# A change to a kernel

A Trainium2 kernel in raw Bass for eight cores. Each change is traced through the code before it is run; then its result is given, and at the end why.

## The inputs

From the reference program:

~~~python
D_MODEL = 2048
BATCH = 1
SEQ = 8192
DEPTH = 1
DEC_BATCH = 128
DEC_SEQ = 8
PAST_LEN = 8192
HEAD_DIM = 64
N_Q_HEADS = 16
N_KV_HEADS = 4
GROUP = N_Q_HEADS // N_KV_HEADS
ATTN_WIDTH = N_Q_HEADS * HEAD_DIM
KV_WIDTH = N_KV_HEADS * HEAD_DIM
WINDOW = 128
BLOCK = 128
CONV_CH = D_MODEL // 2
CONV_WIDTH = 31
D_FF = 256 * (-(-8 * D_MODEL // (3 * 256)))
ROPE_THETA = 10000.0
LN_EPS = 1e-5
ALPHA = (2 * DEPTH) ** 0.25
BETA = (8 * DEPTH) ** -0.25
ATTN_SCALE = HEAD_DIM ** -0.5
NEG = -1e30
N_IN = ATTN_WIDTH + 2 * KV_WIDTH + 2 * CONV_CH + 2 * D_MODEL
SPLITS = tuple(np.cumsum([ATTN_WIDTH, KV_WIDTH, KV_WIDTH, CONV_CH, CONV_CH, D_MODEL]).tolist())
def setup_inputs(seed: int = 0) -> dict:
    key = jax.random.key(seed)
    ks = jax.random.split(key, 26)
    nbuf = min(WINDOW, PAST_LEN)
    f32 = jnp.float32
    def nrm(k, shape, scale):
        return jax.random.normal(k, shape, f32) * scale
    return {
        "x_prompt": nrm(ks[0], (BATCH, SEQ, D_MODEL), 1.0),
        "x_sample": nrm(ks[1], (DEC_BATCH, DEC_SEQ, D_MODEL), 1.0),
        "c_prompt": nrm(ks[2], (BATCH, D_MODEL), 1.0),
        "c_sample": nrm(ks[3], (DEC_BATCH, D_MODEL), 1.0),
        "cache_k_win": nrm(ks[4], (DEPTH, DEC_BATCH, nbuf, N_KV_HEADS, HEAD_DIM), 1.0),
        "cache_v_win": nrm(ks[5], (DEPTH, DEC_BATCH, nbuf, N_KV_HEADS, HEAD_DIM), 1.0),
        "state_conv": nrm(ks[6], (DEPTH, DEC_BATCH, CONV_WIDTH - 1, CONV_CH), 0.5),
        "w_ada": nrm(ks[7], (DEPTH, D_MODEL, 6 * D_MODEL), 0.5 * D_MODEL ** -0.5),
        "b_ada": nrm(ks[8], (DEPTH, 6 * D_MODEL), 0.1),
        "w_in": nrm(ks[9], (DEPTH, D_MODEL, N_IN), D_MODEL ** -0.5),
        "attn_sinks": nrm(ks[10], (DEPTH, N_Q_HEADS), 0.5),
        "w_dw": nrm(ks[11], (DEPTH, CONV_WIDTH, CONV_CH), CONV_WIDTH ** -0.5),
        "b_dw": nrm(ks[12], (DEPTH, CONV_CH), 0.01),
        "cn_gain": 1.0 + nrm(ks[13], (DEPTH, CONV_CH), 0.01),
        "cn_bias": nrm(ks[14], (DEPTH, CONV_CH), 0.01),
        "w_br_attn": nrm(ks[15], (DEPTH, ATTN_WIDTH, D_MODEL), BETA * ATTN_WIDTH ** -0.5),
        "w_br_conv": nrm(ks[16], (DEPTH, CONV_CH, D_MODEL), BETA * CONV_CH ** -0.5),
        "w_out": nrm(ks[17], (DEPTH, D_MODEL, D_MODEL), BETA * D_MODEL ** -0.5),
        "ln1_gain": 1.0 + nrm(ks[18], (DEPTH, D_MODEL), 0.01),
        "ln1_bias": nrm(ks[19], (DEPTH, D_MODEL), 0.01),
        "w_ffn_gate": nrm(ks[20], (DEPTH, D_MODEL, D_FF), D_MODEL ** -0.5),
        "w_ffn_up": nrm(ks[21], (DEPTH, D_MODEL, D_FF), D_MODEL ** -0.5),
        "w_ffn_down": nrm(ks[22], (DEPTH, D_FF, D_MODEL), BETA * D_FF ** -0.5),
        "ln2_gain": 1.0 + nrm(ks[23], (DEPTH, D_MODEL), 0.01),
        "ln2_bias": nrm(ks[24], (DEPTH, D_MODEL), 0.01),
    }
~~~

## The kernel

This version passes the check below. Parts that the changes do not touch are left out, as marked.

~~~python
import numpy as np
from contextlib import ExitStack
import concourse.bass as bass
import concourse.mybir as mybir
from concourse.bass_utils import run_bass_kernel_spmd
F32 = mybir.dt.float32
BF16 = mybir.dt.bfloat16
AF = mybir.ActivationFunctionType
ALU = mybir.AluOpType
AX = mybir.AxisListType
D = 2048
NCORE = 8
# ... lines 13 to 19 left out
GCH = [(96, 512), (512, 896), (896, 1280)]
KCH = [(0, 512), (512, 896), (896, 1280)]
FT = [(0, 16), (16, 32), (32, 44)]
TILES = [8, 0, 1, 2, 3, 4, 5, 6, 7]
ALL = (0, 1, 2, 3, 4, 5, 6, 7)
ATT = [("s", n, 0) for n in range(4)] + [("p", b, i) for b in range(8) for i in range(4)]
NU = len(ATT)
def start_order():
# ... lines 28 to 37 stand in the diff
    steps = [late[2 * n:2 * n + 2] for n in range(4)]
    late = late[8:]
    mixed = []
    for k in range(24):
        mixed += [conv[2 * k], conv[2 * k + 1], late[k]]
    for n in range(32):
        steps.append(mixed[72 * n // 32:72 * (n + 1) // 32])
# ... lines 45 to 53 left out
def ffn_units(th):
    lo, hi = FT[th]
    if th > 0:
        return [(j, c) for j in range(lo, hi) for c in range(3)]
    return [(0, 0), (0, 1), "T7", (1, 0), (1, 1), "T8", (0, 2), (1, 2)] + [(j, c) for j in range(2, hi) for c in range(3)]
def ring_order():
    out = [("ada", v, b) for kind, v, b in [x for x in start_order() if x[0] == "ada"]]
    out += [("glu", i) for i in range(8)] + [("k",), ("v",)] + [("q", i) for i in range(4)]
    for step in PIECES:
        out += [p for p in step if p[0] == "ada"]
    for kind, j in gate_order():
        if kind == "gate":
# ... lines 66 to 74 left out
FIDX = {item: k for k, item in enumerate([x for th in range(3) for x in ffn_units(th) if x not in ("T7", "T8")])}
SLOT = {key: n for n, key in enumerate(ORDER)}
class Flag:
# ... lines 78 to 84 left out
    def note(self, key):
        self.at[key] = self.n
class Landed:
# ... lines 88 to 94 left out
    def note(self, key):
        self.at[key] = self.n
# ... lines 97 to 99 left out
    def wait_ge(self, flag, key):
        value = flag.at[key] if self.final else flag.at.get(key, 0)
        if value > self.seen.get(id(flag), 0):
            self.seen[id(flag)] = value
            self.e.wait_ge(flag.sem, value)
# ... lines 105 to 107 left out
    def go(self, ins, key=None):
        self.flag.up(ins, key)
    def step(self, ins, key=None):
        if self.flag.n > 0:
            ins._wait_ge(self.flag.sem, self.flag.n)
        self.flag.up(ins, key)
def emit(nc, at, bank, final):
    def din(name, shape):
        return nc.dram_tensor(name, list(shape), F32, kind="ExternalInput").ap()
    def dout(name, shape):
        return nc.dram_tensor(name, list(shape), F32, kind="ExternalOutput").ap()
    def dtmp(name, shape):
        return nc.dram_tensor(name, list(shape), F32, kind="Internal").ap()
# ... lines 121 to 157 left out
    with ExitStack() as st:
# ... lines 159 to 162 left out
        def place(name, shape, dt, off):
            return nc.alloc_sbuf_tensor_at(name, list(shape), dt, offset=off)
        pe_done, act_done, dve_done = flag("pe_done"), flag("act_done"), flag("dve_done")
# ... lines 166 to 173 left out
        gf_out = [landed(f"gf{i}_out") for i in range(2)]
# ... lines 175 to 182 left out
        UT = TAB + 3072
        QO = UT + 40960
        GLU = QO + 18432
        GS = GLU + 16896
# ... lines 187 to 191 left out
        TM = MO + 1280
        YO = UT + 126976
        RING = YO + 36864
# ... lines 195 to 204 left out
        mod1 = small("mod1", [128, 2, 16, 17])
# ... lines 206 to 211 left out
        flg = small("flg", [128, 1])
# ... lines 213 to 225 left out
        uT = place("uT", [128, 16, 1280], BF16, UT)
        qT = place("qT", [128, 8, 1152], BF16, QO)
        gluT = place("gluT", [128, 8, 1056], BF16, GLU)
        gs = place("gs", [128, 8, 608], BF16, GS)
# ... lines 230 to 239 left out
        mk = place("mk", [128, 2, 256], BF16, MO)
        msc = place("msc", [128, 128], BF16, MO + 1024)
        zt0 = [place(f"zt0{i}", [128, D], BF16, TM + 4096 * i) for i in range(2)]
        P = [place(f"P{i}", [128, 4, 256], BF16, TM + 2048 * i) for i in range(2)]
        PT = place("PT", [128, 4, 2, 128], BF16, TM + 4096)
        Ob = place("Ob", [128, 256], BF16, TM + 6144)
        sq = [place(f"sq{i}", [128, 384], F32, TM + 6656 + 1536 * i) for i in range(2)]
# ... lines 247 to 254 stand in the diff
        msn = place("msn", [128, 16, 128], BF16, YO + 32768)
        qs = place("qs", [128, 2, 16, 32], BF16, YO)
        Y = place("Y", [128, 8, 3, 384], F32, YO)
        convT = place("convT", [128, 8, 1152], BF16, GLU)
        sg = [place(f"sg{i}", [128, 2, 1152], BF16, GS + 1536 + 4608 * i) for i in range(3)]
        mergedT = place("mergedT", [128, 9, 16, 128], BF16, YO)
        LATE = GS + 1536 + 3 * 4608
# ... lines 262 to 266 left out
        XS = [place("XS0", [128, D], F32, LATE + 24576), place("XS1", [128, D], F32, QO), place("XS2", [128, D], F32, QO + 8192)]
# ... lines 268 to 273 left out
        duR = place("duR", [128, 4096], BF16, YO)
        gain2 = place("gain2", [128, D], F32, YO + 8192)
        bias2 = place("bias2", [128, D], F32, YO + 16384)
        junk = place("junk", [128, D], BF16, YO + 24576)
        ring = [place(f"ring{i}", [128, 4096], BF16, RING + 8192 * i) for i in range(NRING)]
        def pool_program(e):
            pool = Lane(e, None, final)
            def load(*key):
                n = SLOT[key]
                if n >= NRING:
                    pool.wait_ge(pe_done, ("ring", n - NRING))
                    pool.wait_ge(ring_in[n % NRING], n - NRING)
                kind = key[0]
                if kind == "ada":
                    src = wa[key[1] * 8 + key[2]]
                elif kind == "glu":
                    src = w1[key[1]]
                elif kind == "k":
                    src = w1[8]
                elif kind == "v":
                    src = w1[9]
                elif kind == "q":
                    src = w1[10 + key[1]]
                elif kind == "gate":
                    src = wgt[key[1]]
                elif kind == "brw":
                    src = wbr[key[1]]
                elif kind == "wo":
                    src = wo[key[1]]
                elif kind == "gu":
                    src = w4[key[1]]
                elif kind == "dn":
# ... lines 306 to 310 left out
            for key in ORDER:
                load(*key)
                if key == ("glu", 0):
# ... lines 314 to 316 left out
                if key == ("glu", 2):
                    cache_in.up(e.dma_start(out=kcT[:], in_=kcTd.rearrange("p (a s c) -> p a s c", a=2, s=16)))
                if key == ("glu", 4):
                    cache_in.up(e.dma_start(out=vcb[:], in_=vcd.rearrange("p (s c) -> p s c", c=256)), "all")
                if key == ("glu", 6):
                    state_in.up(e.dma_start(out=gs[:, :, 0:480], in_=stTd), "all")
                if key == ("gate", 9):
                    pool.wait_ge(act_done, ("convT", 2, 7))
                    for k in range(3):
                        wo_in[k].up(e.dma_start(out=woR[k][:], in_=wo[k]), "all")
                if key == ("brw", 7):
                    pool.wait_ge(pe_done, ("gate", 15))
                    for k in range(3, 5):
                        wo_in[k].up(e.dma_start(out=woR[k][:], in_=wo[k]), "all")
                if key == ("gu", 36):
                    pool.wait_ge(pe_done, ("down", 1))
                    dx_in.up(e.dma_start(out=dxR[:], in_=w5[16]), "all")
            pool.wait_ge(pe_done, ("gu", 43))
            du_in.up(e.dma_start(out=duR[:], in_=w5[21]), "all")
        def sp_program(e):
            sp = Lane(e, None, final)
# ... lines 338 to 343 stand in the diff
                xs_in[t % 2].up(e.dma_start(out=xs[t % 2][:], in_=xin[t]), t)
                if t == 1:
                    const_in.up(e.dma_start(out=flg[:], in_=flagd))
                    const_in.up(e.dma_start(out=wdwT[:], in_=wdwd.rearrange("p (i w) -> p i w", w=31)))
                    const_in.up(e.dma_start(out=cvT[:], in_=cvd.rearrange("p (i w) -> p i w", w=3)))
                    const_in.up(e.dma_start(out=sink[:], in_=sinkd.rearrange("p (i w) -> p i w", w=4)), "all")
            rope_in.up(e.dma_start(out=rcos[:], in_=ropec))
# ... lines 351 to 356 left out
            for i8 in range(8):
                sp.wait_ge(dve_done, ("gf", i8))
                gf_out[i8 % 2].up(e.dma_start(out=cnew[i8], in_=gf[i8 % 2][:, 226:384]), i8)
            sp.wait_ge(dve_done, "kf")
            kv_out.up(e.dma_start(out=knew, in_=kf[:]))
            sp.wait_ge(act_done, "vf")
            kv_out.up(e.dma_start(out=vnew, in_=vf[:]), "all")
            for k in range(NBSL, 16 + NBSL):
                sp.wait_ge(dve_done, ("row", k - NBSL))
                c0 = ((k - NBSL) % 8) * 256
                row_out[(k - NBSL) % 2].up(e.dma_start(out=modD[(k - NBSL) // 8, :, c0:c0 + 256], in_=rowsb[(k - NBSL) % 2][:]), k - NBSL)
                if k < 16:
                    sp.wait_ge(bsl_in[k % NBSL], k - NBSL)
                    bias_slice(k)
            for k in range(2):
                sp.wait_ge(row_out[k], 14 + k)
            sp.wait_ge(act_done, ("convT", 2, 7))
            xres_in[0].up(e.dma_start(out=XS[0][:], in_=xin[9]), 0)
            sp.wait_ge(pe_done, ("gate", 15))
# ... lines 376 to 379 left out
            sp.wait_ge(pe_done, ("br", 15))
# ... lines 381 to 383 left out
            for p in range(9):
                sp.wait_ge(dve_done, ("x1", p))
                x1_out[p % 3].up(e.dma_start(out=x1D[TILES[p]], in_=XS[p % 3][:]), p)
                if p + 3 < 9:
                    sp.wait_ge(act_done, ("z1", p))
                    sp.wait_ge(x1_out[p % 3], p)
                    xres_in[p % 3].up(e.dma_start(out=XS[p % 3][:], in_=xin[TILES[p + 3] + 1]), p + 3)
            sp.wait_ge(act_done, ("z1", 8))
            sp.wait_ge(pe_done, ("T1", 8))
            for k in range(3):
                sp.wait_ge(x1_out[k], 6 + k)
            sp.wait_ge(pe_done, ("gu", 4))
# ... lines 396 to 398 left out
            for t in range(9):
                sp.wait_ge(pe_done, ("gu", 5 + t))
                xr_in[t].up(e.dma_start(out=XR[:, t, :], in_=x1D[t]), "all")
            sp.wait_ge(pe_done, ("gu", 20))
# ... lines 403 to 405 left out
            sp.wait_ge(du_in, "all")
            lng2_in.up(e.dma_start(out=gain2[:], in_=lngb[2:3, :].broadcast_to([128, D])))
            lng2_in.up(e.dma_start(out=bias2[:], in_=lngb[3:4, :].broadcast_to([128, D])), "all")
            for t in range(9):
                sp.wait_ge(dve_done, ("y", t))
                y_out.up(e.dma_start(out=y_main[t], in_=XR[:, t, :]), "all")
            sp.wait_ge(y_out, "all")
            sp.wait_ge(copy_out, "all")
            sp.wait_ge(kv_out, "all")
            sp.wait_ge(gf_out[0], 6)
            sp.wait_ge(gf_out[1], 7)
        def pe_program(e):
            pe = Lane(e, pe_done, final)
            cursor, holder = {}, {}
            def take(u, among=ALL):
# ... lines 421 to 423 left out
                if b in holder:
                    for reader in (act_done, dve_done):
                        if ("free", holder[b]) in reader.at:
                            pe.wait_ge(reader, ("free", holder[b]))
# ... lines 428 to 434 left out
            def release(*key):
                pe_done.note(("ring", SLOT[key]))
            def group(out, pairs, u=None):
                for i, (lhsT, rhs) in enumerate(pairs):
                    ins = e.matmul(out, lhsT=lhsT, rhs=rhs, start=(i == 0), stop=(i == len(pairs) - 1))
                if u is not None:
                    pe_done.up(ins, u)
            def ada_cols(v, b, among):
                r = slot("ada", v, b)[:].rearrange("p (k c) -> p k c", c=256)
                u = ("ada", v, b)
                p = ps[take(u, among)]
                for jj in range(2):
                    for kc in range(16):
                        ins = e.matmul(p[:, jj * 32:jj * 32 + 17], lhsT=r[:, kc, jj * 128:(jj + 1) * 128], rhs=csT[:, kc, :], start=(kc == 0), stop=(kc == 15))
                pe_done.up(ins, u)
                release("ada", v, b)
            def ada_rows(v, b, among):
                r = slot("ada", v, b)[:].rearrange("p (k c) -> p k c", c=256)
                u = ("ada", v, b)
                p = ps[take(u, among)]
                group(p[0:17, 0:256], [(csT[:, kc, :], r[:, kc, :]) for kc in range(16)], u)
                release("ada", v, b)
            def turn(u, ztile):
                for half in range(2):
                    b = take((*u, half))
                    pv = ps[b][:].bitcast(BF16).rearrange("p (k c) -> p k c", c=128)
                    for k8 in range(8):
                        kc = half * 8 + k8
                        ins = e.transpose(out=pv[:, k8, :], in_=ztile[:, kc * 128:(kc + 1) * 128], identity=identb[:])
                    pe_done.up(ins, (*u, half))
# ... lines 465 to 491 stand in the diff
            for t in range(10):
                u = ("v", t)
                p = ps[take(u)]
                group(p[:, 0:256], [(uT[:, kc, t * 128:(t + 1) * 128], r[:, kc, :]) for kc in range(16)], u)
            release("v")
            for i in range(4):
                proj("q", i, CH, (0, 1))
                release("q", i)
            def scores(n):
                kind, b, i = ATT[n]
                p = [ps[take(("S", n, h), (0, 1, 2, 3))] for h in range(4)]
                if kind == "p":
# ... lines 504 to 522 left out
                pe_done.up(ins, ("S", n))
            def turn_p(n):
                u = ("PT", n)
                pv = ps[take(u, (4,))][:].bitcast(BF16).rearrange("p (h k q) -> p h k q", h=4, k=2)
                pe.wait_ge(act_done, ("exp", n))
# ... lines 528 to 530 left out
                pe_done.up(ins, u)
            def values(n):
                kind, b, i = ATT[n]
                u = ("O", n)
                p = ps[take(u, (5,))]
                pe.wait_ge(act_done, ("free", ("PT", n)))
                for h in range(4):
                    if kind == "p":
# ... lines 539 to 547 left out
                pe_done.up(ins, u)
            def turn_o(n):
                kind, b, i = ATT[n]
                u = ("OT", n)
                pv = ps[take(u, (5,))][:].bitcast(BF16)
                if kind == "p":
# ... lines 554 to 559 left out
                pe_done.up(ins, u)
            def conv(i8, c, h):
# ... lines 562 to 569 left out
                for w in range(16 * h, 31 if h else 16):
                    ins = e.matmul(p[:, 0:npc], lhsT=diag[:, w, :], rhs=gluT[:, i8, c0 + w:c0 + w + npc], start=(w == 0), stop=(w == 30),
                                   skip_group_check=True)
                    if c == 2:
                        ins = e.matmul(p[:, 256:384], lhsT=diag[:, w, :], rhs=gs[:, i8, w * 16:w * 16 + 128], start=False, stop=(w == 30),
                                       skip_group_check=True)
                pe_done.up(ins, (*u, h))
# ... lines 577 to 579 left out
            pe.wait_ge(act_done, ("v", 9))
            pe.wait_ge(dve_done, "qs")
            scores(0)
            for n in range(NU):
# ... lines 584 to 586 left out
                if n > 0:
                    pe.wait_ge(dve_done, ("free", ("O", n - 1)))
                    turn_o(n - 1)
                for kind, *a in PIECES[n]:
                    if kind == "conv":
# ... lines 592 to 597 left out
            pe.wait_ge(dve_done, ("free", ("O", NU - 1)))
            turn_o(NU - 1)
            for kind, j in gate_order():
                if kind == "gate":
                    r = slot("gate", j)[:].rearrange("p (k c) -> p k c", c=256)
                    for w in range(2):
                        for c, (lo, hi) in enumerate(CH):
                            u = ("gate", j, w, c)
                            group(ps[take(u)][:, 0:384], [(r[:, kc, w * 128:(w + 1) * 128], uT[:, kc, lo:hi]) for kc in range(16)], u)
                    release("gate", j)
                    pe_done.note(("gate", j))
                    if j == 0:
                        pe.wait_ge(dve_done, "sums")
                        for c in range(3):
                            for w, src in ((0, ysum), (1, ysq)):
                                u = ("stat", c, w)
                                p = ps[take(u)]
                                pe_done.up(e.matmul(p[:, 0:384], lhsT=onesf[:], rhs=src[:, c, :], start=True, stop=True), u)
                else:
                    r = slot("brw", j // 2)[:].rearrange("p (j k c) -> p j k c", j=2, c=128)
                    pe.wait_ge(dve_done, ("free", ("OT", NU - 1)))
                    for c in range(3):
                        for w, src in ((0, qT), (1, convT)):
                            if w == 1:
                                pe.wait_ge(act_done, ("convT", c, 7))
                            u = ("br", j, c, w)
                            group(ps[take(u)][:, 0:384], [(r[:, j % 2, w * 8 + kc, :], src[:, kc, c * 384:(c + 1) * 384]) for kc in range(8)], u)
                    release("brw", j // 2)
                    pe_done.note(("br", j))
            def turn_x1(p):
                pe.wait_ge(act_done, ("z1", p))
                turn(("T1", p), zt5[p % 2])
            for p, t in enumerate(TILES):
                for n in range(4):
# ... lines 632 to 634 left out
                    for kc in range(16):
                        k = 2 * n + kc // 8
# ... lines 637 to 641 left out
                        ins = e.matmul(pp[:], lhsT=mergedT[:, t, kc, :], rhs=r[:, (kc % 8) * 512:(kc % 8 + 1) * 512], start=(kc == 0), stop=(kc == 15))
                    pe_done.up(ins, u)
                    if n == 1 and p >= 2:
                        turn_x1(p - 2)
            for k in range(5, 8):
                release("wo", k)
            for th in range(3):
                lo, hi = FT[th]
                for item in ffn_units(th):
                    if item in ("T7", "T8"):
                        turn_x1(int(item[1]))
                        continue
                    j, c = item
                    r = slot("gu", j)[:].rearrange("p (w k c) -> p w k c", w=2, c=128)
                    for t in range(3 * c, 3 * c + 3):
                        pe.wait_ge(dve_done, ("uT2", t, 0))
                        pe.wait_ge(dve_done if t == 8 else act_done, ("uT2", t, 1))
                    for w in range(2):
                        u = ("gu", j, c, w)
                        group(ps[take(u)][:, 0:384].rearrange("p (t c) -> p t c", t=3),
                              [(r[:, w, kc, :], mergedT[:, 3 * c:3 * c + 3, kc, :]) for kc in range(16)], u)
                    release("gu", j)
                    pe_done.note(("gu", j))
                if th < 2:
                    for n in range(4):
                        ra, rb = slot("dn", th, n, 0), slot("dn", th, n, 1)
                        for t in range(9):
                            u = ("dn", th, n, t)
                            pe.wait_ge(dve_done, ("hT", hi - 1, t // 3))
                            group(ps[take(u)][:], [(hT[:, kc, t * 128:(t + 1) * 128], (ra if kc < 8 else rb)[:, (kc % 8) * 512:(kc % 8 + 1) * 512])
                                                   for kc in range(16)], u)
                        release("dn", th, n, 0)
                        release("dn", th, n, 1)
                    pe_done.note(("down", th))
                else:
                    def last(u, p, kcs, n, t):
                        for kc in kcs:
                            k = kc // 2
# ... lines 680 to 684 left out
                            c0 = (kc % 2) * 2048 + n * 512
                            ins = e.matmul(p[:], lhsT=hT[:, kc, t * 128:(t + 1) * 128], rhs=r[:, c0:c0 + 512], start=(kc == 0), stop=(kc == 11))
                        if kcs[-1] == 11:
                            pe_done.up(ins, u)
# ... lines 689 to 698 left out
        def act_program(e):
            act = Lane(e, act_done, final)
            def psum(u):
                act.wait_ge(pe_done, u)
                return ps[bank.get(u, 0)]
            act.wait_ge(const_in, "all")
            act.go(e.activation(out=csT[:].rearrange("p k c -> p (k c)"), in_=craw[:], func=AF.Silu), "silu")
            def z0(t):
                act.wait_ge(dve_done, ("aggr", t))
                act.go(e.activation(out=rstd0[:, t % 2:t % 2 + 1], in_=mv[:, 1:2], func=AF.Sqrt, bias=eps_t[:, 0:1], scale=1.0), ("root", t))
                act.wait_ge(dve_done, ("nmr", t))
# ... lines 710 to 734 stand in the diff
                if t >= 8:
                    act.go(e.activation(out=vf[:, t - 8, :], in_=p[:, 0:256], func=AF.Copy), "vf")
                act.go(e.activation(out=vb[:, t, :], in_=p[:, 0:256], func=AF.Copy), ("free", u))
                act_done.note(("v", t))
            def exps(n):
                m = n % 2
                act.wait_ge(dve_done, ("negm", n))
                for h in range(4):
                    p = ps[bank.get(("S", n, h), 0)]
                    act.go(e.activation(out=P[m][:, h, :], in_=p[:, 0:256], func=AF.Exp, bias=sx[:, m, 1, h:h + 1], scale=0.125,
                                        accum_out=sx[:, m, 3, h:h + 1]), ("free", ("S", n, h)))
                act_done.note(("exp", n))
                act.go(e.activation(out=sx[:, m, 4, :], in_=sx[:, m, 2, :], func=AF.Exp), ("esk", n))
            def conv(i8, c):
                k = 3 * i8 + c
                act.wait_ge(pe_done, ("conv", i8, c, 1))
                if k == 0:
                    act.wait_ge(gf_out[0], 6)
                    act.wait_ge(gf_out[1], 7)
                p = ps[bank.get(("conv", i8, c), 0)]
                act.go(e.activation(out=Y[:, i8, c, :], in_=p[:, 0:384], func=AF.Identity, bias=cvT[:, i8, 0:1], scale=1.0), ("free", ("conv", i8, c)))
# ... lines 756 to 760 left out
            for n in range(NU):
                u = ("PT", n)
                p = psum(u)
                act.go(e.activation(out=PT[:].rearrange("p h k q -> p (h k q)"), in_=p[:].bitcast(BF16), func=AF.Copy), ("free", u))
                for i8, c in later:
                    conv(i8, c)
                later = [(a[0], a[1]) for kind, *a in PIECES[n] if kind == "conv" and a[2] == 1]
# ... lines 768 to 771 left out
            def gate(j):
                for w in range(2):
                    for c in range(3):
# ... lines 775 to 777 left out
                        p = psum(u)
                        act.go(e.activation(out=sg[j % 3][:, w, c * 384:(c + 1) * 384], in_=p[:, 0:384], func=AF.Sigmoid), ("free", u))
            for kind, j in gate_order():
                if kind == "gate":
# ... lines 782 to 807 left out
            def turned1(p):
# ... lines 809 to 812 left out
                pv = psum(u)[:].bitcast(BF16).rearrange("p (k c) -> p k c", c=128)
                for k8 in range(8):
                    kc = 8 + k8
                    act.go(e.activation(out=mergedT[:, t, kc, :], in_=pv[:, k8, :], func=AF.Identity, bias=mod2[:, 0, kc, 0:1], scale=mod2[:, 1, kc, 0:1]), ("free", u))
                act_done.note(("uT2", t, 1))
# ... lines 818 to 824 left out
            for th in range(3):
                for item in ffn_units(th):
                    if item in ("T7", "T8"):
                        turned1(int(item[1]))
                        continue
                    u = ("gu", *item, 0)
                    k = FIDX[item]
# ... lines 832 to 836 left out
                    p = psum(u)
                    act.go(e.activation(out=(tA if k % 2 == 0 else tB)[:], in_=p[:, 0:384], func=AF.Silu), ("free", u))
# ... lines 839 to 843 left out
        def dve_program(e):
            dve = Lane(e, dve_done, final)
            def psum(u):
                dve.wait_ge(pe_done, u)
                return ps[bank.get(u, 0)]
# ... lines 849 to 851 left out
            dve.go(e.tensor_scalar(out=bT[:, 1, :], in0=bT[:, 1, :], scalar1=1.0, scalar2=None, op0=ALU.add))
            dve.go(e.tensor_scalar(out=bT[:, 3, :], in0=bT[:, 3, :], scalar1=1.0, scalar2=None, op0=ALU.add), "bT")
            dve.go(e.tensor_scalar(out=nsink[:], in0=sink[:], scalar1=-1.0, scalar2=None, op0=ALU.mult))
            def ada_cols(v, b):
                u = ("ada", v, b)
                dst, src = (mod1, v) if v < 2 else (mod2, v - 3)
                p = psum(u)
                dve.go(e.tensor_tensor(out=dst[:, src, 2 * b:2 * b + 2, :], in0=p[:, 0:64].rearrange("p (j c) -> p j c", j=2)[:, :, 0:17],
                                       in1=bT[:, 2 * (v > 1) + src, 2 * b:2 * b + 2].unsqueeze(2).to_broadcast([128, 2, 17]), op=ALU.add), ("free", u))
            def turned0(t):
                u = ("T0", t, 1)
                p = psum(u)
                dve.go(e.tensor_copy(out=uT[:, 8:16, t * 128:(t + 1) * 128], in_=p[:].bitcast(BF16).rearrange("p (k c) -> p k c", c=128)), ("free", u))
            def stat(t):
                dve.wait_ge(xs_in[t % 2], t)
                dve.fence()
                for c in range(4):
                    dve.go(e.bn_stats(out=stats[:, c, :], in_=xs[t % 2][:, c * 512:(c + 1) * 512]))
                dve.step(e.bn_aggr(out=mv[:], in_=stats[:]), ("aggr", t))
                dve.wait_ge(act_done, ("root", t))
# ... lines 872 to 911 stand in the diff
                ua, ub = (name, i, c, 0), (name, i, c, 1)
                pa = psum(ua)
                dve.step(e.tensor_tensor(out=rt[0][:, 0:n], in0=pa[:, 0:n], in1=rcos[:, lo:hi], op=ALU.mult))
                dve.go(e.tensor_tensor(out=rt[1][:, 0:n], in0=pa[:, 0:n], in1=rsin[:, lo:hi], op=ALU.mult), ("free", ua))
                pb = psum(ub)
                dve.go(e.tensor_tensor(out=rt[2][:, 0:n], in0=pb[:, 0:n], in1=rsin[:, lo:hi], op=ALU.mult))
                dve.go(e.tensor_tensor(out=rt[3][:, 0:n], in0=pb[:, 0:n], in1=rcos[:, lo:hi], op=ALU.mult), ("free", ub))
                dve.step(e.tensor_tensor(out=dst_a, in0=rt[0][:, 0:n], in1=rt[2][:, 0:n], op=ALU.subtract))
                dve.go(e.tensor_tensor(out=dst_b, in0=rt[3][:, 0:n], in1=rt[1][:, 0:n], op=ALU.add), ("rope", name, i, c))
                if fp:
                    dve.go(e.tensor_tensor(out=kf[:, 0, :], in0=rt[0][:, n - 256:n], in1=rt[2][:, n - 256:n], op=ALU.subtract))
                    dve.go(e.tensor_tensor(out=kf[:, 1, :], in0=rt[3][:, n - 256:n], in1=rt[1][:, n - 256:n], op=ALU.add), "kf")
            for c, (lo, hi) in enumerate(KCH):
                rope("k", None, c, lo, hi, kT[:, 0, lo:hi], kT[:, 1, lo:hi], c == 2)
            for i in range(4):
                for c, (lo, hi) in enumerate(CH):
                    rope("q", i, c, lo, hi, qT[:, 2 * i, lo - 128:hi - 128], qT[:, 2 * i + 1, lo - 128:hi - 128], False)
            dve.fence()
            for ab in range(2):
                dve.go(e.tensor_copy(out=qs[:, ab, :, :].rearrange("p s (i t) -> p i t s", i=4),
                                     in_=qT[:, :, 1024:1152].rearrange("p (i a) (t s) -> p a i t s", a=2, s=16)[:, ab, :, :, :]), "qs")
            def biggest(n):
                m = n % 2
                dve.wait_ge(pe_done, ("S", n))
# ... lines 936 to 939 left out
                if n >= 2:
                    dve.wait_ge(act_done, ("esk", n - 2))
                dve.step(e.scalar_tensor_tensor(out=sx[:, m, 1, :], in0=sx[:, m, 0, :], scalar=-0.125, in1=nsink[:, i, :], op0=ALU.mult, op1=ALU.min))
                dve.step(e.tensor_tensor(out=sx[:, m, 2, :], in0=sx[:, m, 1, :], in1=sink[:, i, :], op=ALU.add), ("negm", n))
            def recip(n):
                m = n % 2
                dve.wait_ge(act_done, ("esk", n))
                dve.step(e.tensor_tensor(out=sx[:, m, 3, :], in0=sx[:, m, 3, :], in1=sx[:, m, 4, :], op=ALU.add))
                dve.step(e.reciprocal(out=sx[:, m, 5, :], in_=sx[:, m, 3, :]))
            def norm(n):
                u = ("O", n)
                p = psum(u)
                dve.step(e.tensor_tensor(out=Ob[:].rearrange("p (h d) -> p h d", h=4), in0=p[:, 0:256].rearrange("p (h d) -> p h d", h=4),
                                         in1=sx[:, n % 2, 5, :].unsqueeze(2).to_broadcast([128, 4, 64]), op=ALU.mult), ("free", u))
            def turned_o(n):
                kind, b, i = ATT[n]
                u = ("OT", n)
                pv = psum(u)[:].bitcast(BF16)
                if kind == "p":
                    dve.go(e.tensor_copy(out=qT[:, 2 * i:2 * i + 2, b * 128:(b + 1) * 128], in_=pv[:, 0:256].rearrange("p (g q) -> p g q", g=2)), ("free", u))
                else:
                    dst = qT[:, :, 1024:1152].rearrange("p (i g) (t s) -> p g i t s", g=2, s=16)
                    src = pv[:, 0:512].rearrange("p (h g x i t) -> p h g x i t", h=4, g=2, x=2, i=4)
                    for h in range(4):
                        for x in range(2):
                            half = slice(64 * x, 64 * x + 64)
                            for g in range(2):
                                dve.go(e.tensor_copy(out=dst[half, g, :, :, 4 * b + h], in_=src[half, h, g, x, :, :]), ("free", u))
            def sums(i8, c):
                k = 3 * i8 + c
                dve.wait_ge(act_done, ("sq", k))
# ... lines 971 to 973 left out
                else:
                    dve.step(e.tensor_tensor(out=ysum[:, c, :], in0=ysum[:, c, :], in1=Y[:, i8, c, :], op=ALU.add))
                    dve.go(e.tensor_tensor(out=ysq[:, c, :], in0=ysq[:, c, :], in1=sq[k % 2][:], op=ALU.add), ("sum", k))
            def diagonal(i8, h):
                lo, hi = (0, 16) if h == 0 else (16, 31)
                if i8 > 0:
                    dve.wait_ge(pe_done, ("conv", i8 - 1, 2, h))
                dve.go(e.tensor_tensor(out=diag[:, lo:hi, :], in0=identb[:].unsqueeze(1).to_broadcast([128, hi - lo, 128]),
                                       in1=wdwT[:, i8, lo:hi].unsqueeze(2).to_broadcast([128, hi - lo, 128]), op=ALU.mult), ("diag", i8, h))
# ... lines 983 to 991 left out
            for n in range(NU):
# ... lines 993 to 1001 left out
                for kind, *a in PIECES[n]:
                    if kind == "ada" and a[0] in (2, 5):
                        u = ("ada", *a)
# ... lines 1005 to 1007 left out
                        p = psum(u)
                        dve.go(e.tensor_tensor(out=rowsb[rows % 2][:], in0=p[0:17, 0:256], in1=bsl[rows % NBSL][:], op=ALU.add), ("free", u))
                        dve_done.note(("row", rows))
                        rows += 1
                    elif kind == "ada":
                        ada_cols(*a)
                    elif kind == "conv":
# ... lines 1015 to 1024 left out
            dve_done.note("sums")
            turned_o(NU - 1)
            for c in range(3):
                pm = psum(("stat", c, 0))
                dve.step(e.tensor_copy(out=cm[:, c, :], in_=pm[:, 0:384]), ("free", ("stat", c, 0)))
                dve.step(e.tensor_tensor(out=cr[:, c, :], in0=cm[:, c, :], in1=cm[:, c, :], op=ALU.mult))
                pq = psum(("stat", c, 1))
                dve.step(e.tensor_tensor(out=cr[:, c, :], in0=pq[:, 0:384], in1=cr[:, c, :], op=ALU.subtract), ("free", ("stat", c, 1)))
                dve_done.note(("cvar", c))
            for c in range(3):
                dve.wait_ge(act_done, ("croot", c))
                dve.go(e.reciprocal(out=cr[:, c, :], in_=cr[:, c, :]))
                for i8 in range(8):
                    dve.step(e.tensor_tensor(out=Y[:, i8, c, :], in0=Y[:, i8, c, :], in1=cm[:, c, :], op=ALU.subtract))
                    dve.step(e.tensor_tensor(out=Y[:, i8, c, :], in0=Y[:, i8, c, :], in1=cr[:, c, :], op=ALU.mult), ("cnorm", c, i8))
            dve.wait_ge(act_done, ("convT", 2, 7))
            for j in range(16):
                for c in range(3):
                    ua, uc = ("br", j, c, 0), ("br", j, c, 1)
                    pa = psum(ua)
                    dve.wait_ge(act_done, ("free", ("gate", j, 1, c)))
                    dve.step(e.tensor_tensor(out=tA[:], in0=pa[:, 0:384], in1=sg[j % 3][:, 0, c * 384:(c + 1) * 384], op=ALU.mult), ("free", ua))
                    pc = psum(uc)
                    dve.go(e.tensor_tensor(out=tB[:], in0=pc[:, 0:384], in1=sg[j % 3][:, 1, c * 384:(c + 1) * 384], op=ALU.mult), ("free", uc))
                    dve.step(e.tensor_tensor(out=mergedT[:, 3 * c:3 * c + 3, j, :], in0=tA[:].rearrange("p (t c) -> p t c", t=3),
                                             in1=tB[:].rearrange("p (t c) -> p t c", t=3), op=ALU.add), ("merged", j, c))
            def resid(u, n, G, X, col, first, key):
                p = psum(u)
                cs = slice(n * 512, (n + 1) * 512)
                dve.step(e.tensor_tensor(out=tW[:], in0=p[:], in1=G[:, cs], op=ALU.mult), ("free", u))
# ... lines 1055 to 1068 left out
            def before1(p):
                pp = p % 2
                dve.wait_ge(act_done, ("var1", p))
# ... lines 1072 to 1075 left out
            def before2(p):
                pp = p % 2
                dve.wait_ge(act_done, ("var2", p))
                root(pp, 8)
                dve.step(e.tensor_tensor(out=ln[:, pp, 9:10], in0=ln[:, pp, 5:6], in1=ln[:, pp, 8:9], op=ALU.mult), ("nmr2", p))
            def turned1(p):
                t = TILES[p]
                for half in range(2 if t == 8 else 1):
                    u = ("T1", p, half)
                    pv = psum(u)[:].bitcast(BF16).rearrange("p (k c) -> p k c", c=128)
                    for k8 in range(8):
                        kc = half * 8 + k8
# ... lines 1088 to 1113 left out
            def mult(j, c):
                k = FIDX[(j, c)]
                u = ("gu", j, c, 1)
                dve.wait_ge(act_done, ("free", ("gu", j, c, 0)))
                p = psum(u)
                jj = j % 16
                dve.go(e.tensor_tensor(out=hT[:, jj, c * 384:(c + 1) * 384], in0=p[:, 0:384], in1=(tA if k % 2 == 0 else tB)[:], op=ALU.mult), ("free", u))
                dve_done.note(("hT*", k))
                dve_done.note(("hT", j, c))
            for th in range(3):
                lo, hi = FT[th]
# ... lines 1125 to 1129 left out
                if th < 2:
                    if th == 0:
                        dve.wait_ge(g2_in, "all")
                    for n in range(4):
                        cs = slice(n * 512, (n + 1) * 512)
# ... lines 1135 to 1139 left out
                            dve.step(e.tensor_tensor(out=tW[:], in0=p[:], in1=(g2s if t == 8 else g2p)[:, cs], op=ALU.mult), ("free", u))
# ... lines 1141 to 1145 left out
            def after(t):
                pp = t % 2
                dve.wait_ge(act_done, ("var3", t))
# ... lines 1149 to 1184 left out
def kernel(x_prompt, x_sample, c_prompt, c_sample, cache_k_win, cache_v_win, state_conv,
# ... lines 1186 to 1192 left out
    glu = [np.concatenate([1536 + np.arange(i * 128, (i + 1) * 128), 2560 + np.arange(i * 128, (i + 1) * 128)]) for i in range(8)]
# ... lines 1194 to 1267 left out
    return tuple(np.ascontiguousarray(a).astype(np.float32) for a in out)
~~~

## The check

Each version is built for the chip and then run in the instruction-level simulator with its race detector on. The run must end, and the outputs must be finite and agree with the reference within bounds. A version can fail by a data race, a semaphore race, a deadlock, NaN or inf, wrong values, a read of memory that it has not written, or a refusal by the build. The simulator fills memory that was never written with NaN and refuses most reads of bytes that still belong to an earlier tile.

## Change 1, to the kernel above

~~~diff
--- before.py
+++ after.py
@@ -28,10 +28,15 @@
     out, t = [], 0
     for k in range(16):
         out.append(("ada", k % 2, k // 2))
-        while t < 10 and (t + 1) * 16 <= (k + 1) * 10:
+        if k in (3, 5, 7, 9):
             out.append(("T", t))
             t += 1
     return out
+def glu_order():
+    out = [("glu", 0, 0), ("glu", 1, 0), ("T", 4), ("T", 5), ("T", 6), ("glu", 2, 0), ("glu", 3, 0), ("glu", 0, 1), ("glu", 1, 1),
+           ("T", 7), ("T", 8), ("T", 9), ("glu", 2, 1), ("glu", 3, 1)]
+    return out + [("glu", i, 2) for i in range(4)] + [("glu", i, c) for i in range(4, 8) for c in range(3)]
+GIDX = {(i, c): k for k, (i, c) in enumerate([x[1:] for x in glu_order() if x[0] == "glu"])}
 def pieces():
     late = [("ada", 2, b) for b in range(8)] + [("ada", v, b) for b in range(8) for v in (3, 4)] + [("ada", 5, b) for b in range(8)]
     conv = [("conv", i8, c, h) for i8 in range(8) for c in range(3) for h in range(2)]
@@ -247,8 +252,8 @@
         cm = place("cm", [128, 3, 384], F32, TM)
         cr = place("cr", [128, 3, 384], F32, TM + 4608)
         xs = [place(f"xs{i}", [128, D], F32, YO + 8192 * i) for i in range(2)]
-        sgt = [place(f"sgt{i}", [128, 416], F32, YO + 1664 * i) for i in range(2)]
-        gf = [place(f"gf{i}", [128, 384], F32, YO + 3328 + 1536 * i) for i in range(2)]
+        sgt = [place(f"sgt{i}", [128, 416], F32, QO + 1664 * i) for i in range(2)]
+        gf = [place(f"gf{i}", [128, 384], F32, QO + 3328 + 1536 * i) for i in range(2)]
         rt = [place(f"rt{i}", [128, 512], F32, YO + 6400 + 2048 * i) for i in range(4)]
         kcT = place("kcT", [128, 2, 16, 128], BF16, YO + 16384)
         vcb = place("vcb", [128, 16, 256], BF16, YO + 24576)
@@ -338,6 +343,8 @@
             const_in.up(e.dma_start(out=craw[:], in_=cT))
             const_in.up(e.dma_start(out=bT[:], in_=badaT.rearrange("p (v c) -> p v c", v=4)))
             for t in range(10):
+                if t == 4:
+                    sp.wait_ge(pe_done, ("ada", 1, 5))
                 if t >= 2:
                     sp.wait_ge(act_done, ("z", t - 2))
                     sp.wait_ge(xs_in[t % 2], t - 2)
@@ -465,27 +472,34 @@
                 pe_done.note(u)
             pe.wait_ge(ident_in, "ident")
             pe.wait_ge(act_done, "silu")
+            def turn_x(t):
+                pe.wait_ge(act_done, ("z", t))
+                turn(("T0", t), zt0[t % 2])
             for item in start_order():
                 if item[0] == "ada":
                     ada_cols(item[1], item[2], ALL)
                 else:
-                    pe.wait_ge(act_done, ("z", item[1]))
-                    turn(("T0", item[1]), zt0[item[1] % 2])
-            def proj(name, i, chunks, ws):
+                    turn_x(item[1])
+            def proj(name, i, chunks, ws, cs=(0, 1, 2)):
                 r = slot(name, i) if i is not None else slot(name)
                 rv = r[:].rearrange("p (k c) -> p k c", c=256)
-                for c, (lo, hi) in enumerate(chunks):
+                for c in cs:
+                    lo, hi = chunks[c]
                     for w in ws:
                         u = (name, i, c, w)
                         p = ps[take(u)]
                         for kc in range(16):
-                            pe.wait_ge(dve_done, ("u", kc))
+                            pe.wait_ge(dve_done, ("u", c, kc))
                             ins = e.matmul(p[:, 0:hi - lo], lhsT=rv[:, kc, w * 128:(w + 1) * 128], rhs=uT[:, kc, lo:hi],
                                            start=(kc == 0), stop=(kc == 15))
                         pe_done.up(ins, u)
-            for i8 in range(8):
-                proj("glu", i8, GCH, (1, 0))
-                release("glu", i8)
+            for kind, *a in glu_order():
+                if kind == "T":
+                    turn_x(a[0])
+                else:
+                    proj("glu", a[0], GCH, (1, 0), (a[1],))
+                    if a[1] == 2:
+                        release("glu", a[0])
             proj("k", None, KCH, (0, 1))
             release("k")
             r = slot("v")[:].rearrange("p (k c) -> p k c", c=256)
@@ -710,25 +724,37 @@
                 if t >= 2:
                     act.wait_ge(pe_done, ("T0", t - 2))
                 act.go(e.activation(out=zt0[t % 2][:], in_=xs[t % 2][:], func=AF.Identity, bias=nmr0[:, t % 2:t % 2 + 1], scale=rstd0[:, t % 2:t % 2 + 1]), ("z", t))
+            def turned0(t):
+                u = ("T0", t, 0)
+                p = psum(u)
+                act.go(e.activation(out=uT[:, 0:8, t * 128:(t + 1) * 128], in_=p[:].bitcast(BF16).rearrange("p (k c) -> p k c", c=128), func=AF.Copy), ("free", u))
             z0(0)
             for item in start_order():
                 if item[0] == "T":
                     t = item[1]
-                    if t + 1 < 10:
+                    if t < 3:
                         z0(t + 1)
-                    u = ("T0", t, 0)
-                    p = psum(u)
-                    act.go(e.activation(out=uT[:, 0:8, t * 128:(t + 1) * 128], in_=p[:].bitcast(BF16).rearrange("p (k c) -> p k c", c=128), func=AF.Copy), ("free", u))
-            act_done.note("start")
-            for i8 in range(8):
-                for c, (lo, hi) in enumerate(GCH):
-                    u = ("glu", i8, c, 1)
-                    k = 3 * i8 + c
-                    p = psum(u)
-                    if k >= 2:
-                        act.wait_ge(dve_done, ("sgt", k - 2))
-                    act.go(e.activation(out=sgt[k % 2][:, 0:hi - lo], in_=p[:, 0:hi - lo], func=AF.Sigmoid), ("free", u))
-                    act_done.note(("sgt", k))
+                    turned0(t)
+            for kind, *a in glu_order():
+                if kind == "T":
+                    t = a[0]
+                    if t not in (6, 9):
+                        z0(t + 1)
+                    turned0(t)
+                    continue
+                i8, c = a
+                lo, hi = GCH[c]
+                k = GIDX[(i8, c)]
+                if (i8, c) in ((0, 0), (0, 1)):
+                    z0(4 if c == 0 else 7)
+                u = ("glu", i8, c, 1)
+                p = psum(u)
+                if k == 0:
+                    act.wait_ge(dve_done, ("nmr", 3))
+                if k >= 2:
+                    act.wait_ge(dve_done, ("sgt", k - 2))
+                act.go(e.activation(out=sgt[k % 2][:, 0:hi - lo], in_=p[:, 0:hi - lo], func=AF.Sigmoid), ("free", u))
+                act_done.note(("sgt", k))
             for t in range(10):
                 u = ("v", t)
                 p = psum(u)
@@ -872,40 +898,65 @@
                 dve.go(e.reciprocal(out=rstd0[:, t % 2:t % 2 + 1], in_=rstd0[:, t % 2:t % 2 + 1]))
                 dve.step(e.tensor_scalar(out=nmr0[:, t % 2:t % 2 + 1], in0=mv[:, 0:1], scalar1=rstd0[:, t % 2:t % 2 + 1], scalar2=-1.0,
                                          op0=ALU.mult, op1=ALU.mult), ("nmr", t))
+            def modulate(c, kc):
+                if kc == 0:
+                    dve.wait_ge(act_done, ("free", ("T0", 3 * c + 3, 0)))
+                lo, hi = KCH[c]
+                hi = min(hi, 1152)
+                x = uT[:, kc, lo:hi]
+                dve.step(e.tensor_scalar(out=x, in0=x, scalar1=mod1[:, 1, kc, 0:1], scalar2=mod1[:, 0, kc, 0:1], op0=ALU.mult, op1=ALU.add), ("u", c, kc))
+                if c == 2:
+                    v = uT[:, kc, 1152:1280].rearrange("p (t s) -> p t s", s=16)
+                    dve.go(e.tensor_tensor(out=v, in0=v, in1=mod1[:, 1, kc, 1:17].unsqueeze(1).to_broadcast([128, 8, 16]), op=ALU.mult))
+                    dve.step(e.tensor_tensor(out=v, in0=v, in1=mod1[:, 0, kc, 1:17].unsqueeze(1).to_broadcast([128, 8, 16]), op=ALU.add), ("u", c, kc))
             stat(0)
+            ready, turned = [], 0
             for item in start_order():
                 if item[0] == "ada":
                     ada_cols(item[1], item[2])
+                    if item[1] == 1:
+                        ready += [2 * item[2], 2 * item[2] + 1]
                 else:
                     t = item[1]
-                    if t < 9:
+                    if t < 3:
                         stat(t + 1)
                     turned0(t)
-            dve.wait_ge(act_done, ("free", ("T0", 9, 0)))
-            for kc in range(16):
-                dve.step(e.tensor_scalar(out=uT[:, kc, 0:1152], in0=uT[:, kc, 0:1152], scalar1=mod1[:, 1, kc, 0:1], scalar2=mod1[:, 0, kc, 0:1],
-                                         op0=ALU.mult, op1=ALU.add))
-                v = uT[:, kc, 1152:1280].rearrange("p (t s) -> p t s", s=16)
-                dve.go(e.tensor_tensor(out=v, in0=v, in1=mod1[:, 1, kc, 1:17].unsqueeze(1).to_broadcast([128, 8, 16]), op=ALU.mult))
-                dve.step(e.tensor_tensor(out=v, in0=v, in1=mod1[:, 0, kc, 1:17].unsqueeze(1).to_broadcast([128, 8, 16]), op=ALU.add), ("u", kc))
-            for i8 in range(8):
-                for c, (lo, hi) in enumerate(GCH):
-                    u = ("glu", i8, c, 0)
-                    k = 3 * i8 + c
-                    p = psum(u)
-                    dve.wait_ge(act_done, ("sgt", k))
-                    if c < 2:
-                        dve.go(e.tensor_tensor(out=gluT[:, i8, lo - 96:hi - 96], in0=p[:, 0:hi - lo], in1=sgt[k % 2][:, 0:hi - lo], op=ALU.mult), ("free", u))
-                        dve_done.note(("sgt", k))
-                        if c == 0:
-                            dve.step(e.tensor_scalar(out=gluT[:, i8, 0:32], in0=gluT[:, i8, 0:32], scalar1=flg[:, 0:1], scalar2=None, op0=ALU.mult))
-                    else:
-                        if i8 >= 2:
-                            dve.wait_ge(gf_out[i8 % 2], i8 - 2)
-                        dve.step(e.tensor_tensor(out=gf[i8 % 2][:], in0=p[:, 0:384], in1=sgt[k % 2][:, 0:384], op=ALU.mult), ("free", u))
-                        dve_done.note(("sgt", k))
-                        dve.step(e.tensor_copy(out=gluT[:, i8, 800:1056], in_=gf[i8 % 2][:, 0:256]))
-                        dve.go(e.tensor_copy(out=gs[:, i8, 480:608], in_=gf[i8 % 2][:, 256:384]), ("gf", i8))
+                    turned = t + 1
+                if turned == 4:
+                    for kc in ready:
+                        modulate(0, kc)
+                    ready = []
+            def glu(i8, c):
+                lo, hi = GCH[c]
+                u = ("glu", i8, c, 0)
+                k = GIDX[(i8, c)]
+                p = psum(u)
+                dve.wait_ge(act_done, ("sgt", k))
+                if c < 2:
+                    dve.go(e.tensor_tensor(out=gluT[:, i8, lo - 96:hi - 96], in0=p[:, 0:hi - lo], in1=sgt[k % 2][:, 0:hi - lo], op=ALU.mult), ("free", u))
+                    dve_done.note(("sgt", k))
+                    if c == 0:
+                        dve.step(e.tensor_scalar(out=gluT[:, i8, 0:32], in0=gluT[:, i8, 0:32], scalar1=flg[:, 0:1], scalar2=None, op0=ALU.mult))
+                else:
+                    if i8 >= 2:
+                        dve.wait_ge(gf_out[i8 % 2], i8 - 2)
+                    dve.step(e.tensor_tensor(out=gf[i8 % 2][:], in0=p[:, 0:384], in1=sgt[k % 2][:, 0:384], op=ALU.mult), ("free", u))
+                    dve_done.note(("sgt", k))
+                    dve.step(e.tensor_copy(out=gluT[:, i8, 800:1056], in_=gf[i8 % 2][:, 0:256]))
+                    dve.go(e.tensor_copy(out=gs[:, i8, 480:608], in_=gf[i8 % 2][:, 256:384]), ("gf", i8))
+            for kind, *a in glu_order():
+                if kind == "T":
+                    t = a[0]
+                    if t not in (6, 9):
+                        stat(t + 1)
+                    turned0(t)
+                    if t in (6, 9):
+                        for kc in range(16):
+                            modulate(t // 3 - 1, kc)
+                else:
+                    if tuple(a) in ((0, 0), (0, 1)):
+                        stat(4 if a[1] == 0 else 7)
+                    glu(*a)
             dve.wait_ge(rope_in, "all")
             def rope(name, i, c, lo, hi, dst_a, dst_b, fp):
                 n = hi - lo
~~~

### Trace

1. Hunks, in diff order.
- `start_order`: T0 to T3 fall after k = 3, 5, 7, 9. New `glu_order` and `GIDX` put T4 to T9 among the glu chunks.
- `sgt` and `gf` move from `YO` to `QO`, at the same inner offsets.
- SP: the load of x tile 4 waits for `("ada", 1, 5)`.
- PE: `turn_x`; `proj` takes chunk lists and waits on `("u", c, kc)`; the glu loop follows `glu_order`, with release at chunk 2.
- ACT: `z0`, `turned0` and the sigmoids follow `glu_order`; the note `"start"` is removed; a wait on `("nmr", 3)` is added.
- DVE: `modulate` works by chunk; `glu` is interleaved with stats and turns.

2. Does the new order hold together? `start_order` gives ada k = 0..3, T0, k = 4, 5, T1, k = 6, 7, T2, k = 8, 9, T3, then k = 10..15. `glu_order` has 24 glu items: (0..3, 0), (0..3, 1), (0..3, 2), then 4..7 with three chunks each. T4, T5, T6 follow (1,0); T7, T8, T9 follow (1,1). `GIDX` numbers them 0..23, and ACT and DVE both use it, so sgt parities agree. `("sgt", k-2)` at k = 2, item (2,0), names item (0,0), already passed on DVE. The numbering closes.

3. Can the statistics chain deadlock? DVE does stat(1) at T0, stat(2) at T1, stat(3) at T2; ACT does z0(1), z0(2), z0(3) at the same items. Then stat(4)/z0(4) come at (0,0), 5 at T4, 6 at T5, 7 at (0,1), 8 at T7, 9 at T8. PE reaches T4 after glu (0,0) and (1,0), and z(4) needs stat(4), T0,2 and x tile 4. SP's wait on `("ada", 1, 5)` names k = 11, which PE issues after T3 and which depends on nothing from tile 4. Tile 6's load waits for z(4), and stat(6) comes at T5. No cycle appears in the printed orders.

4. Is `modulate` ready and covered? After T3, `ready` holds b = 0..4, that is kc 0..9; kc = 0 waits for ACT's T0,3 half. Then k = 11, 13, 15 add 10..15, so chunk 0 covers all 16. Chunk 1 (512..896, tiles 4..6) runs after T6 and waits for T6; chunk 2 (896..1152 plus 1152..1280) after T9 and waits for T9. The indices 3c+3 give 3, 6, 9. `GCH[0]` 96..512, `GCH[1]` and `GCH[2]` stay inside those chunks. The leading `dve.step` waits for all earlier DVE work, which covers mod1 and DVE's own uT copies; the sample pair in chunk 2 follows that step, and its second instruction is also a step. For chunk 2 the key ends at the later note, so PE sees both parts. This closes.

5. Do the two-slot scalars survive? ACT writes `rstd0` slot 0 for tile 4 only after its wait for `("aggr", 4)`, which DVE posts after its own wait for `("root", 3)`, and that counts after z(2); DVE overwrites `nmr0` slot 0 only after `("root", 4)`, which counts after z(2). `zt0[0]` for tile 4 waits for T0,2. The slots hold.

6. Does holding four glu weights exhaust the ring? Releases come at (0,2), (1,2) and so on, in slot order. Glu 0 to 3 must coexist, so the ring needs four slots. `NRING` is left out, so no failure can be drawn. The removed note `"start"` might have a reader in an omitted SP or pool line; none is printed.

7. Who owns QO? `qT` is `[128, 8, 1152]` BF16 at `QO`: rows of 2304 bytes. `sgt` covers 0..3328, `gf0` 3328..4864, `gf1` 4864..6400. The sgt accesses end with DVE reads of both slots that waited for ACT's writes, and the same DVE later writes qT. Its wait in the first q combination, `dve.step(... out=dst_a ...)`, covers earlier DVE reads. No open pair there.

8. What about the outgoing reads of `gf`? SP issues `gf_out[i8 % 2].up(e.dma_start(out=cnew[i8], in_=gf[i8 % 2][:, 226:384]), i8)` after `("gf", i8)`. It reads gf0 at QO+4232..4864 and gf1 at QO+5768..6400. DVE waits `gf_out[i8 % 2]` for `i8 - 2`: at i8 = 2 for transfer 0, at i8 = 5 for transfer 3, at i8 = 7 for transfer 5. Transfers 6 and 7 get no DVE wait.

9. Which later writes hit those bytes? `rope("q", i, c, ...)` writes `qT[:, 2 * i, ...]` and `qT[:, 2 * i + 1, ...]`. For i = 0, row 1 spans 2304..4608; columns 964..1151 are bytes 4232..4608 of gf0. For i = 1, row 2 spans 4608..6912; columns 0..127 finish gf0's exported part, and columns 580..895 are gf1's bytes 5768..6400. Thus q tensors 0 and 1 overwrite the source of transfers 6 and 7.

10. Does anything order them indirectly? DVE before the q writes waits on `rope_in`, on PE's k and q groups, and on its own flag. PE's k and q groups wait on DVE's `u` keys, and its k, v and q groups on bank frees. ACT waits for `gf_out[0]` at 6 and `gf_out[1]` at 7 only in `conv` at k == 0. PE runs its conv pieces after `pe.wait_ge(dve_done, "qs")`, which follows all q writes. That wait guarded the old address, where `Y` overlaid gf. SP's `kv_out` is not awaited by DVE before the q writes, and `dve.fence()` stands after the q loop. `rope` is fully printed and has no such wait.

11. Could the earlier `("gf", 7)` signal serve? It orders the DMA's start after DVE's write, not a later DVE write after the DMA's read. The Trainium skill's DMA page makes the full completion increment the proof that a transfer is done, and no path carries that to DVE here. The k and v work probably gives the transfer time to end, but elapsed time is not an order.

12. Is the old YO area otherwise safe? `rt` at YO+6400 overlaps the xs slots; DVE passed T9's ACT turn, hence z(9), before rope. `qs` at YO follows likewise. These close.

13. The forecast rests on steps 8 to 10: DMA reads of gf 6 and 7 against DVE writes of qT, unordered on every schedule. The ring depth and the `"start"` readers stay lesser unknowns. A data race is expected.

Verdict before the run: it fails with a data race (chance of passing: 10 in 100).

### Result

The version failed with a data race.

~~~text
RaceCondition: Single-core race (core 0)
WRITE(qT_73) without proper synchronization with prior op READ(gf0_102) that updates gf0_out to 64, but this WRITE only waited on gf0_out >= 48. The prior op is SDMA packets on HWDGE queue of SP (qSPDynamicHW) engines 0,1,2,3,4,5,6,7,8,9,10,11,12,13,14,15 (#29 on engine 0).
Prior Instruction I-652 :  SP DMACopy out=[dt.float32@cnew_set+121344:[[158, 128], [1, 158]]] in=[dt.float32@gf0_102_set+226:[[384, 128], [1, 158]]] queue=qSPDynamicHW mode=Copy oob_is_err=True cce_op=AluOpType.bypass single_packet=False ant_dge_precooked=True  update:S[gf0_out]+=16
Current Instruction I-17811 : DVE TensorTensor out=[dt.bfloat16@qT_73_set+1920:[[9216, 128], [1, 384]]] in=[dt.float32@rt3_107_set:[[512, 128], [1, 384]], dt.float32@rt1_105_set:[[512, 128], [1, 384]]] op=AluOpType.add  update:S[dve_done]++1
~~~

## Trying a fix

Steps 8 to 10 found this. The read is transfer 6 from `gf0_102`, which takes `gf0_out` to 64. DVE waited only for 48, before gf 6. The write at `qT_73` element 1920 is `rope("q", 0, 2)`'s `dst_b`. Transfer 7 needs the same wait before q 1.

~~~diff
--- before.py
+++ after.py
@@ -975,4 +975,6 @@
             for c, (lo, hi) in enumerate(KCH):
                 rope("k", None, c, lo, hi, kT[:, 0, lo:hi], kT[:, 1, lo:hi], c == 2)
+            dve.wait_ge(gf_out[0], 6)
+            dve.wait_ge(gf_out[1], 7)
             for i in range(4):
                 for c, (lo, hi) in enumerate(CH):
~~~

Each slot carries four transfers, so both waits ask for the full 64 before DVE's first `qT` write. SP starts transfers 6 and 7 after `gf` signals that DVE has already posted, and its earlier transfers were already awaited by DVE, so no cycle forms. The k combinations write outside `QO` and may proceed. The remaining risk is an earlier occupant of `QO` in left-out lines, or another fault that this race hid. Chance of passing: 88 in 100.

The patched version passed the check.

The run confirms that the two waits order transfers 6 and 7 before the q writes; no run tested the second alone, and the patched version was not run on a chip. The patch cures the fault. It gives up the overlap of these transfers with q 0's first writes; the second wait could stand before q 1. That the k combinations write outside `QO` rests on the left-out placements of `kT` and `kf`.

## Why change 1 failed

By the Trainium skill's page on DMA bandwidth and descriptors, only the full increment proves that a transfer is complete. In the starting kernel `gf` lay under `Y`, and ACT's waits on `gf_out` in `conv` at `k == 0` protected that overlay. Change 1 put `gf` under `qT`, which DVE writes before those waits. On a chip a late transfer could export rotated q bytes in `cnew`; whether timing would ever allow it is not run.

The trace in hindsight. The forecast was right. Steps 8 to 10 decided it, and they hold. The message confirms the `gf0` half; the `gf1` half is not named by it, but follows from the same code.

Step 6 rested on the unprinted `NRING`, and on unseen readers of `"start"`. The patched version keeps both as they are and adds only two waits, so in the simulator neither doubt is a fault. Step 10's account of bank frees relies on the partly unprinted `take`. Step 11's remark on elapsed time is a guess, not run.

To carry over. When a change moves a buffer that an outgoing DMA reads, list every later compute writer of the bytes that it reads at the new address, and check that each is ordered, by its own wait or through another engine's, after that transfer's full completion; a wait that guarded the old address may come too late.
